# A change to a kernel

A Trainium2 kernel in raw Bass for eight cores. Each change is traced through the code before it is run; then its result is given, and at the end why.

## The inputs

From the reference program:

~~~python
D_MODEL = 1024
BATCH = 8
SEQ = 2048
DEPTH = 1
HEAD_DIM = 64
N_HEADS_A = 8
N_KV_A = 2
N_HEADS_B = 8
N_KV_B = 2
WIDTH_A = N_HEADS_A * HEAD_DIM
WIDTH_B = N_HEADS_B * HEAD_DIM
MIX_WIDTH = WIDTH_A + WIDTH_B
KV_A = N_KV_A * HEAD_DIM
KV_B = N_KV_B * HEAD_DIM
SPLIT_SIZES = (WIDTH_A, KV_A, KV_A, WIDTH_A, WIDTH_B, KV_B, KV_B, WIDTH_B)
IN_COLS = sum(SPLIT_SIZES)
Q_BLOCK = 128
WINDOW = 128
GRID_W = 64
ROPE_THETA = 10000.0
N_BUCKETS = 32
MAX_DISTANCE = 128
EPS = 1e-6
MASK_VALUE = -1e30
def setup_inputs(seed: int = 0) -> dict:
    key = jax.random.key(seed)
    ks = jax.random.split(key, 14)
    f32 = jnp.float32
    x = jax.random.normal(ks[0], (BATCH, SEQ, D_MODEL), f32)
    c = jax.random.normal(ks[1], (BATCH, D_MODEL), f32)
    w_ada = jax.random.normal(ks[2], (DEPTH, D_MODEL, 3 * D_MODEL), f32) * (0.3 * D_MODEL ** -0.5)
    b_ada = jax.random.normal(ks[3], (DEPTH, 3 * D_MODEL), f32) * 0.01
    g_pre = 1.0 + 0.05 * jax.random.normal(ks[4], (DEPTH, D_MODEL), f32)
    g_post = 1.0 + 0.05 * jax.random.normal(ks[5], (DEPTH, D_MODEL), f32)
    w_in = jax.random.normal(ks[6], (DEPTH, D_MODEL, IN_COLS), f32) * D_MODEL ** -0.5
    qn_a = 1.0 + 0.05 * jax.random.normal(ks[7], (DEPTH, HEAD_DIM), f32)
    kn_a = 1.0 + 0.05 * jax.random.normal(ks[8], (DEPTH, HEAD_DIM), f32)
    sink_b = jax.random.normal(ks[9], (DEPTH, N_HEADS_B), f32)
    w_out = jax.random.normal(ks[10], (DEPTH, MIX_WIDTH, D_MODEL), f32) * MIX_WIDTH ** -0.5
    rel_table = jax.random.normal(ks[11], (N_BUCKETS, N_HEADS_B), f32) * 0.5
    return {"x": x, "c": c, "w_ada": w_ada, "b_ada": b_ada, "g_pre": g_pre,
            "g_post": g_post, "w_in": w_in, "qn_a": qn_a, "kn_a": kn_a,
            "sink_b": sink_b, "w_out": w_out, "rel_table": rel_table}
~~~

## The kernel

This version passes the check below. Parts that the changes do not touch are left out, as marked.

~~~python
import contextlib
import numpy as np
import concourse.bass as bass
import concourse.mybir as mybir
from concourse.bass_utils import run_bass_kernel_spmd
F32 = mybir.dt.float32
BF16 = mybir.dt.bfloat16
AF = mybir.ActivationFunctionType
ALU = mybir.AluOpType
AX = mybir.AxisListType
S = 2048
D = 1024
NT = 16
KC = 8
# ... lines 15 to 46 left out
def build_program():
    nc = bass.Bass("TRN2", target_bir_lowering=False)
    def din(name, shape):
        return nc.dram_tensor(name, list(shape), F32, kind="ExternalInput").ap()
# ... lines 51 to 74 left out
    with contextlib.ExitStack() as stack:
        TOTAL_WORDS = 52880
        big = stack.enter_context(nc.sbuf_tensor("big", [128, TOTAL_WORDS], F32))
        psum = stack.enter_context(nc.psum_tensor("psum", [128, 8, 512], F32))
        def sem(name):
            return stack.enter_context(nc.semaphore(name))
# ... lines 81 to 92 left out
        o_X = region(1024)
# ... lines 94 to 99 left out
        def f32v(o, n, parts=slice(0, 128)):
            return big[parts, o:o + n]
        def bf16v(o, nwords, parts=slice(0, 128)):
            return big[parts, o:o + nwords].bitcast(BF16)
        hT = bf16v(o_hT, 8192).rearrange("p (k t) -> p k t", k=8)
        GT = bf16v(o_G, 8192).rearrange("p (k t) -> p k t", k=8)
        QKA = bf16v(o_QKA, 5120).rearrange("p (k t) -> p k t", k=5)
        QB = bf16v(o_QB, 4096).rearrange("p (k t) -> p k t", k=4)
        KB = bf16v(o_KB, 1024)
        V = bf16v(o_V, 2048).rearrange("p (b d) -> p b d", b=16)
        BT = f32v(o_BT, 3072).rearrange("p (h j) -> p h j", h=8)
        GG = f32v(o_GG, 1024)
        Wqkv = bf16v(o_W, 3584).rearrange("p (k n) -> p k n", k=8)
        wslot = [bf16v(o_W + i * 512, 512).rearrange("p (k n) -> p k n", k=8) for i in range(12)]
        woslot = [bf16v(o_W + i * 512, 512) for i in range(12)]
        wgate = bf16v(o_W + 7 * 512, 2048).rearrange("p (k n) -> p k n", k=8)
        grow = big[0:1, o_W + 1024:o_W + 2048]
        SLOT_KB, SLOT_QB, SLOT_GB = 7, (8, 9, 10, 11), (0, 1, 2, 3)
        SLOT_GA = (4, 5, 6, 4)
        SLOT_WO = (0, 1, 5, 6, 2, 3, 7, 8)
# ... lines 120 to 130 left out
        cact_bf = bf16v(small(4), 4)
# ... lines 132 to 141 left out
        sinkb = f32v(small(8), 8)
        nsink = f32v(small(8), 8)
        nm = f32v(small(128), 128)
        den = f32v(small(128), 128)
        es = f32v(small(128), 128)
        ones_f = f32v(small(128), 128)
# ... lines 148 to 162 left out
        oh = big[0:32, o_BT + 8:o_BT + 520]
        frow = big[0:8, o_BT + 520:o_BT + 1032]
        madd = big[0:8, o_BT + 1032:o_BT + 1544]
        PT = [bf16v(o_A + i * 512, 512).rearrange("p (u q) -> p u q", u=2) for i in range(4)]
# ... lines 167 to 172 stand in the diff
        ytile = [f32v(o_QKA + i * 1024, 1024) for i in range(3)]
        xr = [f32v(o_QB + i * 1024, 1024) for i in range(3)]
        junk5 = PT[0]
        def bank(b, parts=slice(0, 128)):
            return psum[parts, b, :]
        def bank_bf(b):
            return psum[:, b, :].bitcast(BF16)
        lo, hi = slice(0, 64), slice(64, 128)
        d_c, d_bada, d_gpre, d_gains, d_rope = sem("d_c"), sem("d_bada"), sem("d_gpre"), sem("d_gains"), sem("d_rope")
        d_rel, d_oh, d_madd, d_sink, d_cbf = sem("d_rel"), sem("d_oh"), sem("d_madd"), sem("d_sink"), sem("d_cbf")
        d_scr, d_bt, d_bgate, d_gpost = sem("d_scr"), sem("d_bt"), sem("d_bgate"), sem("d_gpost")
        d_wada = [sem(f"d_wada{i}") for i in range(4)]
        d_wgate = sem("d_wgate")
        d_xt = [sem(f"d_xt{i}") for i in range(NXT)]
        d_wqk, d_wv = sem("d_wqk"), sem("d_wv")
        d_slot = [sem(f"d_slot{i}") for i in range(12)]
        d_wo = [sem(f"d_wo{i}") for i in range(8)]
        d_shuf = [sem(f"d_shuf{i}") for i in range(12)]
        d_ptb = [sem(f"d_ptb{i}") for i in range(2)]
        d_xr = [sem(f"d_xr{i}") for i in range(3)]
        d_out = [sem(f"d_out{i}") for i in range(3)]
        s_init, s_cexp, s_cact, s_mod, s_a1 = sem("s_init"), sem("s_cexp"), sem("s_cact"), sem("s_mod"), sem("s_a1")
        s_sq1, s_ln1, s_rstd, s_xn, s_T, s_hT = sem("s_sq1"), sem("s_ln1"), sem("s_rstd"), sem("s_xn"), sem("s_T"), sem("s_hT")
        s_rtab, s_brow, s_frow, s_nsink = sem("s_rtab"), sem("s_brow"), sem("s_frow"), sem("s_nsink")
        s_rmm, s_rsq, s_rss, s_rln, s_rrq = sem("s_rmm"), sem("s_rsq"), sem("s_rss"), sem("s_rln"), sem("s_rrq")
# ... lines 198 to 204 stand in the diff
        s_bp0 = sem("s_bp0")
        s_y, s_ysq, s_yln, s_yrstd, s_yt, s_yadd = sem("s_y"), sem("s_ysq"), sem("s_yln"), sem("s_yrstd"), sem("s_yt"), sem("s_yadd")
        def rope_banks(r):
# ... lines 208 to 259 stand in the diff
            e.dma_start(out=c_sb, in_=cT_d).then_inc(d_c, 16)
            e.dma_start(out=badaT, in_=badaT_d).then_inc(d_bada, 16)
            e.dma_start(out=gpreT, in_=gpreT_d).then_inc(d_gpre, 16)
# ... lines 263 to 269 left out
            e.dma_start(out=sinkb, in_=bass.AP(sink_d.tensor, 0, [[0, 128], [1, 8]])).then_inc(d_sink, 16)
# ... lines 271 to 273 left out
            for nt in range(4):
                for tb in range(NXT + 4 * nt, min(NXT + 4 * nt + 4, NT)):
# ... lines 276 to 282 left out
                if nt == 2:
                    e.wait_ge(d_scr, 16)
                    e.dma_start(out=BT, in_=bass.AP(scr_t, 127, [[511, 128], [65536, 8], [1, 384]])).then_inc(d_bt, 16)
            e.dma_start(out=GG[0:1, :], in_=gpost_d).then_inc(d_gpost, 16)
            for n in range(NT):
                for hb in range(2):
                    e.wait_ge(s_bn, 2 * n + hb + 1)
                    if n == 0:
                        e.wait_ge(s_bp0, hb + 1)
# ... lines 292 to 299 stand in the diff
            for tb in range(NT):
                e.wait_ge(s_yadd, tb + 1)
                e.dma_start(out=out_v[tb], in_=ytile[tb % 3]).then_inc(d_out[tb % 3], 16)
                if tb + 3 < NT:
                    e.dma_start(out=xr[tb % 3], in_=x_v[tb + 3]).then_inc(d_xr[tb % 3], 16)
            for i in range(3):
                e.wait_ge(d_out[i], 16 * len(range(i, NT, 3)))
        def sp_shuffle(e, r, nt):
            tsl = slice(nt * 512, (nt + 1) * 512)
            st = stage[r % 2]
            e.wait_ge(s_rst, r + 1)
            for q in range(4):
                if r % 3 == 0:
                    d0 = 64 * (q % 2) + 32 * (q // 2)
                    e.dma_start(out=QKA[d0:d0 + 32, 4, tsl], in_=st[32 * q:32 * q + 32, 0, :]).then_inc(d_shuf[r], 16)
                else:
                    for s in range(2):
                        d0 = 64 * (q // 2) + 32 * s
                        e.dma_start(out=QKA[d0:d0 + 32, 2 * (r % 3 - 1) + q % 2, tsl], in_=st[32 * q:32 * q + 32, s, :]).then_inc(d_shuf[r], 16)
        def pool_program(e):
# ... lines 320 to 324 left out
            for i in range(5):
                e.dma_start(out=wslot[7 + i], in_=win_v[:, :, 896 + i * 128:1024 + i * 128]).then_inc(d_slot[7 + i], 16)
# ... lines 327 to 334 left out
            for i in range(4):
                e.dma_start(out=wslot[SLOT_GB[i]], in_=win_v[:, :, 2048 + i * 128:2176 + i * 128]).then_inc(d_slot[SLOT_GB[i]], 16)
                if i < 3:
                    e.dma_start(out=wslot[SLOT_GA[i]], in_=win_v[:, :, 1536 + i * 128:1664 + i * 128]).then_inc(d_slot[SLOT_GA[i]], 16)
            for n in range(NT):
# ... lines 340 to 353 stand in the diff
                    e.wait_ge(s_g2, 2)
                    for ch in range(4, 8):
                        e.dma_start(out=woslot[SLOT_WO[ch]], in_=wout_v[:, ch, :]).then_inc(d_wo[ch], 16)
        def pool_rope(e, r):
# ... lines 358 to 361 left out
            if r % 3 == 0:
                e.tensor_tensor(out=a[lo, 0, :], in0=a[lo, 0, :], in1=b[lo, 0, :], op=ALU.subtract).then_inc(s_radd, 1)
                e.wait_ge(s_radd, 2 * r + 1)
                e.tensor_tensor(out=a[hi, 0, :], in0=a[hi, 0, :], in1=b[hi, 0, :], op=ALU.add).then_inc(s_radd, 1)
            else:
                e.tensor_tensor(out=a[:, 0, :], in0=a[:, 0, :], in1=b[:, 0, :], op=ALU.subtract).then_inc(s_radd, 1)
                e.tensor_tensor(out=a[:, 1, :], in0=a[:, 1, :], in1=b[:, 1, :], op=ALU.add).then_inc(s_radd, 1)
        def pool_b_norm(e, n, hb):
            c0, c1 = keys(n)
            jsl = slice(128 * c0, 128 * c1)
            i0 = 8 * n + 4 * hb
            e.wait_ge(s_br, 2 * n + hb + 1)
            if n == 0:
                e.memset(P4[hb][:, :, 0:128], 0.0).then_inc(s_bp0, 1)
            if n >= 1:
                e.wait_ge(d_ptb[hb], 16 * n)
            e.tensor_tensor(out=P4[hb][:, :, jsl], in0=s4[hb][:, :, jsl], in1=den[:, i0:i0 + 4].unsqueeze(2).broadcast_to([128, 4, 128 * (c1 - c0)]),
                            op=ALU.mult).then_inc(s_bn, 1)
        def pe_program(e):
# ... lines 381 to 386 left out
            for cb in range(4):
                e.wait_ge(d_wada[cb], 16)
                for j in range(4):
                    fc = cb * 4 + j
                    for kc in range(KC):
                        mm = e.matmul(bank(7)[:, fc:fc + 1], wab[cb][:, kc, j * 128:(j + 1) * 128], cact_bf[:, kc:kc + 1],
                                      start=(kc == 0), stop=(kc == KC - 1))
                mm.then_inc(s_mod, 1)
            pe_transpose(e, 0, (2, 3))
            e.wait_ge(s_frow, 1)
            for nt in range(4):
# ... lines 398 to 409 left out
                else:
                    pe_pre(e, 0)
                    pe_rope_sum(e, r + 2)
                    for i in range(1, len(pre_jobs)):
# ... lines 414 to 434 stand in the diff
                pe_out(e, tb)
        def pe_transpose(e, nt, fills):
            for f in fills:
                tps = bank_bf(f % 2).rearrange("p (k t) -> p k t", k=2)
                if 4 * nt + f >= 2:
                    e.wait_ge(s_hT, 2 * (4 * nt + f - 1))
                for i in range(4):
                    e.wait_ge(s_xn, 4 * nt + i + 1)
                    for k in range(2):
                        kc = 2 * f + k
                        mm = e.transpose(tps[:, k, i * 128:(i + 1) * 128], xn[i][:, kc * 128:(kc + 1) * 128], ident_bf)
                mm.then_inc(s_T, 1)
        def pe_rope_proj(e, r, nt):
            ba, bb = rope_banks(r)
            tsl = slice(nt * 512, (nt + 1) * 512)
# ... lines 450 to 458 left out
            else:
                c0 = 128 + 256 * (r % 3 - 1)
                cols = ((ba, c0), (bb, c0 + 128))
            for b, c0 in cols:
                for kc in range(KC):
                    mm = e.matmul(bank(b), Wqkv[:, kc, c0:c0 + 128], hT[:, kc, tsl], start=(kc == 0), stop=(kc == KC - 1))
# ... lines 465 to 474 left out
        def pe_v(e, i):
# ... lines 476 to 478 left out
            if i >= 1:
                e.wait_ge(s_vev, i)
            for half in range(2):
                tb = 2 * i + half
                for kc in range(KC):
                    mm = e.matmul(bank(7)[:, half * 256:(half + 1) * 256], hT[:, kc, tb * 128:(tb + 1) * 128], Wqkv[:, kc, 640:896],
                                  start=(kc == 0), stop=(kc == KC - 1))
            mm.then_inc(s_v, 1)
        def pe_pre(e, i):
            k, j, nt = pre_jobs[i]
            slot = SLOT_KB if k == "kb" else SLOT_QB[j]
            if nt == 0:
                e.wait_ge(d_slot[slot], 16)
            if i < 2:
                e.wait_ge(s_hT, 32)
            if i >= 2:
                e.wait_ge(s_pfe, i - 1)
            for kc in range(KC):
                mm = e.matmul(bank(i % 2), wslot[slot][:, kc, :], hT[:, kc, nt * 512:(nt + 1) * 512], start=(kc == 0), stop=(kc == KC - 1))
            mm.then_inc(s_pf, 1)
        def pe_a_qk(e, i):
            hp, qc, kb = itersA[i]
            sL, sU = a_banks(i)
            if hp == 0 and qc == 0 and kb % 4 == 0:
                e.wait_ge(d_shuf[3 * (kb // 4)], 64)
# ... lines 504 to 510 stand in the diff
            if i >= 2:
                e.wait_ge(s_exp, i - 1)
            qsl, ksl = slice(qc * 512, (qc + 1) * 512), slice(kb * 128, (kb + 1) * 128)
            e.matmul(bank(sL), QKA[lo, 4, ksl], QKA[lo, hp, qsl], start=True, stop=True)
            e.matmul(bank(sU), QKA[hi, 4, ksl], QKA[hi, hp, qsl], start=True, stop=True).then_inc(s_qk, 1)
        def pe_a_pv(e, i):
            hp, qc, kb = itersA[i]
            g = i // NT
            pt = PT[i % 4]
            st, sp_ = (kb == 0), (kb == NT - 1)
            if i == 0:
                e.wait_ge(s_rt, n_rt(12))
                e.wait_ge(s_vev, 8)
            if kb == 0 and g >= 1:
                e.wait_ge(s_apc, 2 * g)
            e.wait_ge(s_exp, i + 1)
            e.matmul(bank(OB1, lo), V[:, kb, 0:64], pt[:, 0, :], start=st, stop=sp_)
# ... lines 528 to 608 stand in the diff
            if tb % 4 == 0:
                e.wait_ge(s_ap, 6 * (13 + tb // 4))
                e.wait_ge(s_bo, min(tb + 4, NT))
            if tb < 2:
                e.wait_ge(s_exp, nA - 1 + tb)
            if tb >= 2:
                e.wait_ge(s_yt, tb - 1)
            for n in range(2):
                for ch in range(8):
                    mm = e.matmul(bank(b0 + n), GT[:, ch, tb * 128:(tb + 1) * 128], woslot[SLOT_WO[ch]][:, n * 512:(n + 1) * 512],
                                  start=(ch == 0), stop=(ch == 7))
            mm.then_inc(s_y, 1)
        def act_program(e):
            e.wait_ge(d_c, 16)
            e.activation(out=e_sb, in_=c_sb, func=AF.Exp, scale=-1.0).then_inc(s_cexp, 1)
            e.wait_ge(s_init, 6)
            act_x(e, 0)
            for nt in range(4):
# ... lines 627 to 633 left out
                act_rope_sq(e, r + 2)
                act_rope_rq(e, r + 1)
                act_v(e, 2 * nt + 1)
# ... lines 637 to 653 stand in the diff
                e.wait_ge(s_y, tb + 1)
                e.activation(out=junk5, in_=yps, func=AF.Square, accum_out=ss5[:, tb:tb + 1]).then_inc(s_ysq, 1)
                e.wait_ge(s_ysq, tb + 1)
                e.activation(out=rstd5[:, tb:tb + 1], in_=ss5[:, tb:tb + 1], func=AF.Ln, scale=1.0 / D, bias=4 * EPS).then_inc(s_yln, 1)
                e.wait_ge(s_yln, tb + 1)
                e.activation(out=rstd5[:, tb:tb + 1], in_=rstd5[:, tb:tb + 1], func=AF.Exp, scale=-0.5).then_inc(s_yrstd, 1)
        def act_x(e, nt):
            for tb in range(4 * nt, 4 * nt + 4):
# ... lines 662 to 664 left out
                e.activation(out=junk, in_=xt[tb % NXT], func=AF.Square, accum_out=ss1[:, tb:tb + 1]).then_inc(s_sq1, 1)
            bsl = slice(4 * nt, 4 * nt + 4)
            e.wait_ge(s_sq1, 4 * nt + 4)
            e.activation(out=rstd1[:, bsl], in_=ss1[:, bsl], func=AF.Ln, scale=1.0 / D, bias=EPS).then_inc(s_ln1, 1)
            e.wait_ge(s_ln1, nt + 1)
            e.activation(out=rstd1[:, bsl], in_=rstd1[:, bsl], func=AF.Exp, scale=-0.5).then_inc(s_rstd, 1)
# ... lines 671 to 679 left out
        def act_rope_rq(e, r):
# ... lines 681 to 683 left out
            e.activation(out=rq[r % 2], in_=bank(6), func=AF.Ln, scale=1.0 / 64, bias=EPS).then_inc(s_rln, 1)
            e.wait_ge(s_rln, r + 1)
            e.activation(out=rq[r % 2], in_=rq[r % 2], func=AF.Exp, scale=-0.5).then_inc(s_rrq, 1)
        def act_v(e, i):
            e.wait_ge(s_v, i + 1)
            e.activation(out=V[:, 2 * i:2 * i + 2, :], in_=bank(7).rearrange("p (b d) -> p b d", b=2), func=AF.Copy).then_inc(s_vev, 1)
        def act_pre(e, i):
            k, j, nt = pre_jobs[i]
            tsl = slice(nt * 512, (nt + 1) * 512)
            e.wait_ge(s_pf, i + 1)
            if i == 0:
                e.wait_ge(s_xn, NT)
            e.activation(out=KB[:, tsl] if k == "kb" else QB[:, j, tsl], in_=bank(i % 2), func=AF.Copy).then_inc(s_pfe, 1)
        def act_a_exp(e, i):
            sL, sU = a_banks(i)
            e.wait_ge(s_qk, i + 1)
            if i == 0:
                e.wait_ge(s_rt, n_rt(12))
            if i >= 4:
# ... lines 703 to 725 stand in the diff
            e.memset(ones_f, 1.0).then_inc(s_init, 1)
            e.memset(ss1, 0.0).then_inc(s_init, 1)
            e.memset(ss5, 0.0).then_inc(s_init, 1)
            e.memset(den, 0.0).then_inc(s_init, 1)
            e.memset(nm, 0.0).then_inc(s_init, 1)
            e.wait_ge(s_cexp, 1)
            e.tensor_scalar(out=e_sb, in0=e_sb, scalar1=1.0, scalar2=1.0, op0=ALU.add, op1=ALU.mult).then_inc(s_cact, 1)
# ... lines 733 to 737 left out
            e.tensor_copy(out=cact_bf, in_=cact_f).then_inc(s_cact, 1)
            dve_xn(e, 0)
            e.wait_ge(d_sink, 16)
            e.tensor_scalar(out=nsink, in0=sinkb, scalar1=-1.0, scalar2=1.0, op0=ALU.mult, op1=ALU.mult).then_inc(s_nsink, 1)
            e.wait_ge(s_brow, 1)
            e.wait_ge(d_madd, 16)
            e.scalar_tensor_tensor(out=frow, in0=bank(6, slice(0, 8)), scalar=8.0, in1=madd, op0=ALU.mult, op1=ALU.add).then_inc(s_frow, 1)
# ... lines 745 to 747 left out
            e.tensor_tensor(out=modT, in0=bank(7)[:, 0:16], in1=badaT[:, 0:16], op=ALU.add).then_inc(s_a1, 1)
            e.wait_ge(s_a1, 1)
            e.scalar_tensor_tensor(out=a1, in0=modT[:, 8:16], scalar=1.0, in1=gpreT, op0=ALU.add, op1=ALU.mult).then_inc(s_a1, 1)
# ... lines 751 to 764 left out
                dve_rope_out(e, r + 2)
            e.wait_ge(s_rst, 12)
            e.wait_ge(d_shuf[10], 128)
# ... lines 768 to 799 stand in the diff
                e.wait_ge(s_yrstd, tb + 1)
                if tb >= 3:
                    e.wait_ge(d_out[yi], 16 * (tb // 3))
                e.scalar_tensor_tensor(out=ytile[yi].rearrange("p (u q) -> p u q", u=2), in0=psum[:, b0:b0 + 2, :], scalar=rstd5[:, tb:tb + 1],
                                       in1=GG.rearrange("p (u q) -> p u q", u=2), op0=ALU.mult, op1=ALU.mult).then_inc(s_yt, 1)
                e.wait_ge(s_yt, tb + 1)
                e.wait_ge(d_xr[yi], 16 * (tb // 3 + 1))
                e.tensor_tensor(out=ytile[yi], in0=ytile[yi], in1=xr[yi], op=ALU.add).then_inc(s_yadd, 1)
        def dve_xn(e, nt):
            e.wait_ge(s_rstd, nt + 1)
            if nt >= 1:
                e.wait_ge(s_T, 4 * nt)
            for i in range(4):
                tb = 4 * nt + i
                e.tensor_scalar_mul(out=xn[i], in0=xt[tb % NXT], scalar1=rstd1[:, tb:tb + 1]).then_inc(s_xn, 1)
        def dve_hT(e, nt):
            for kc in range(KC):
                if kc % 2 == 0:
                    e.wait_ge(s_T, 4 * nt + kc // 2 + 1)
                src = bank_bf((kc // 2) % 2).rearrange("p (k t) -> p k t", k=2)
                e.tensor_scalar(out=hT[:, kc, nt * 512:(nt + 1) * 512], in0=src[:, kc % 2, :], scalar1=a1[:, kc:kc + 1], scalar2=modT[:, kc:kc + 1],
                                op0=ALU.mult, op1=ALU.add).then_inc(s_hT, 1)
        def dve_rope_t(e, r, nt):
            ba, bb = rope_banks(r)
            tsl = slice(nt * 512, (nt + 1) * 512)
# ... lines 825 to 830 left out
            if r % 3 == 0:
                g = gains[:, 2:3]
                e.scalar_tensor_tensor(out=a[:, 0, :], in0=bank(ba), scalar=g, in1=cosT[:, tsl], op0=ALU.mult, op1=ALU.mult).then_inc(s_rt, 1)
                e.scalar_tensor_tensor(out=b[lo, 0, :], in0=bank(ba, hi), scalar=g[hi], in1=sinT[hi, tsl], op0=ALU.mult, op1=ALU.mult).then_inc(s_rt, 1)
                e.scalar_tensor_tensor(out=b[hi, 0, :], in0=bank(ba, lo), scalar=g[lo], in1=sinT[lo, tsl], op0=ALU.mult, op1=ALU.mult).then_inc(s_rt, 1)
            else:
# ... lines 837 to 839 left out
                e.scalar_tensor_tensor(out=a[:, 1, :], in0=bank(bb), scalar=gs, in1=cosT[:, tsl], op0=ALU.mult, op1=ALU.mult).then_inc(s_rt, 1)
                e.scalar_tensor_tensor(out=b[:, 1, :], in0=bank(ba), scalar=gf, in1=sinT[:, tsl], op0=ALU.mult, op1=ALU.mult).then_inc(s_rt, 1)
# ... lines 842 to 850 left out
        def dve_a_copy(e, g):
            e.wait_ge(s_pv, NT * (g + 1))
            if g >= 1:
                e.wait_ge(s_ap, 6 * g)
            e.tensor_copy(out=Rs, in_=bank(OB2)).then_inc(s_apc, 1)
            e.tensor_copy(out=Os, in_=bank(OB1)).then_inc(s_apc, 1)
        def dve_a_recip(e, g, k):
            qsl = slice(128 * k, 128 * k + 128)
            if k == 0:
                e.wait_ge(s_apc, 2 * g + 2)
            e.reciprocal(out=Rs[:, qsl], in_=Rs[:, qsl]).then_inc(s_ap, 1)
        def dve_a_post(e, g):
# ... lines 863 to 909 stand in the diff
            e.wait_ge(s_bex, 4 * k + 4)
            e.wait_ge(s_bes, k + 1)
            e.tensor_tensor(out=den[:, i0:i0 + 4], in0=den[:, i0:i0 + 4], in1=es[:, i0:i0 + 4], op=ALU.add).then_inc(s_bden, 1)
            e.wait_ge(s_bden, k + 1)
            e.reciprocal(out=den[:, i0:i0 + 4], in_=den[:, i0:i0 + 4]).then_inc(s_br, 1)
        def dve_b_out(e, n):
# ... lines 916 to 923 stand in the diff
            def _(e):
                sp_program(e)
            @block.gpsimd
            def _(e):
                pool_program(e)
            @block.tensor
            def _(e):
                pe_program(e)
            @block.scalar
            def _(e):
                act_program(e)
            @block.vector
            def _(e):
# ... lines 937 to 939 left out
def _host_inputs(x, c, w_ada, b_ada, g_pre, g_post, w_in, qn_a, kn_a, sink_b, w_out, rel_table):
# ... lines 941 to 955 left out
    qa, ka, va, ga = w_in[:, 0:512], w_in[:, 512:640], w_in[:, 640:768], w_in[:, 768:1280]
    qb, kb, vb, gb = w_in[:, 1280:1792], w_in[:, 1792:1920], w_in[:, 1920:2048], w_in[:, 2048:2560]
# ... lines 958 to 1002 left out
~~~

## The check

Each version is built for the chip and then run in the instruction-level simulator with its race detector on. The run must end, and the outputs must be finite and agree with the reference within bounds. A version can fail by a data race, a semaphore race, a deadlock, NaN or inf, wrong values, a read of memory that it has not written, or a refusal by the build. The simulator fills memory that was never written with NaN and refuses most reads of bytes that still belong to an earlier tile. The race detector takes semaphore waits and drains, with what follows from them, as order. Queue order serves between TensorE's matmuls and transposes, except in the row-tile case below; on another engine it does not order a compute instruction's write after an earlier compute instruction's read, whatever the distance. It also counts as data races, when nothing orders them, two engines on one PSUM bank and 32-partition quadrant, reads included; two matmuls from different row tiles of one tiling mode into one bank and quadrant; and two Pool instructions in which different Q7 cores both read or both write the same 16 partitions, the cores being counted from each operand's start partition. A wait on an engine's compute instruction covers its earlier compute instructions. Most reads of SBUF or PSUM bytes last written under another tensor's name are refused, padding included.

## Change 1, to the kernel above

~~~diff
--- before.py
+++ after.py
@@ -167,6 +167,7 @@
         Os = f32v(o_A + 2048, 512)
         Rs = f32v(o_A + 2560, 512)
         etmp = [f32v(o_A + 3072 + i * 512, 512) for i in range(2)]
+        xg = [f32v(o_X + i * 512, 512) for i in range(2)]
         s4 = [f32v(o_B + i * 1536, 1536).rearrange("p (h j) -> p h j", h=4) for i in range(2)]
         P4 = [bf16v(o_B + 3072 + i * 768, 768).rearrange("p (h j) -> p h j", h=4) for i in range(2)]
         PTB = [bf16v(o_B + 4608 + i * 1536, 1536).rearrange("p (b q) -> p b q", b=24) for i in range(2)]
@@ -198,7 +199,7 @@
         s_rt, s_radd, s_rst = sem("s_rt"), sem("s_radd"), sem("s_rst")
         s_v, s_vev, s_pf, s_pfe = sem("s_v"), sem("s_vev"), sem("s_pf"), sem("s_pfe")
         s_qk, s_exp, s_pv, s_apc, s_ap = sem("s_qk"), sem("s_exp"), sem("s_pv"), sem("s_apc"), sem("s_ap")
-        s_f, s_kq, s_tanh, s_gt = sem("s_f"), sem("s_kq"), sem("s_tanh"), sem("s_gt")
+        s_f, s_fev, s_tanh, s_gt = sem("s_f"), sem("s_fev"), sem("s_tanh"), sem("s_gt")
         s_g1, s_gr, s_g2, s_gg = sem("s_g1"), sem("s_gr"), sem("s_g2"), sem("s_gg")
         s_bqk, s_ttr, s_bts, s_bex, s_bes = sem("s_bqk"), sem("s_ttr"), sem("s_bts"), sem("s_bex"), sem("s_bes")
         s_bden, s_br, s_bn, s_bpv, s_bo = sem("s_bden"), sem("s_br"), sem("s_bn"), sem("s_bpv"), sem("s_bo")
@@ -208,52 +209,49 @@
             return (2, 3) if r % 2 == 0 else (4, 5)
         def n_rt(r):
             return 11 * (r // 3) + (0, 3, 7)[r % 3]
-        pre_jobs = [("kb", 0, 0), ("qb", 0, 0), ("qb", 1, 0), ("qb", 2, 0), ("qb", 3, 0), ("kb", 0, 1)]
+        pre_jobs = [("kb", 0, 0), ("qb", 0, 0), ("qb", 1, 0), ("qb", 2, 0), ("qb", 3, 0), ("kb", 0, 1), ("kb", 0, 2), ("kb", 0, 3)]
+        NP = len(pre_jobs)
         itersA = [(hp, qc, kb) for hp in range(4) for qc in range(4) for kb in range(NT)]
         nA = len(itersA)
         def a_banks(i):
             return (0, 1) if i % 2 == 0 else (2, 3)
         OB1, OB2 = 4, 5
-        aux = [[] for _ in range(nA)]
+        nM = nA // 2
+        others = [("gb", 3, 0)]
+        for nt in range(1, 4):
+            others += [("qb", j, nt) for j in range(4)] + [("gb", j, nt) for j in range(4)]
+        work = [[] for _ in range(nM + 1)]
+        feats = []
+        def place(m, job):
+            feats.append(job)
+            work[m].append(job + (0,))
+            work[m + 1].append(job + (1,))
         for G in range(16):
-            b = 16 * G
-            for j in range(4):
-                aux[b + 2 * j].append(("bqk", G, j))
-            if G >= 1:
-                aux[b + 3].append(("bpv", G - 1, 0))
-            aux[b + 8].append(("ga", G // 4, G % 4))
-        for j in range(4):
-            aux[(10, 11, 13, 14)[j]].append(("gb", j, 0))
-        for nt in range(1, 4):
-            todo = ([("kb", 0, nt + 1)] if nt < 3 else []) + [("qb", j, nt) for j in range(4)] + [("gb", j, nt) for j in range(4)]
-            for k, job in enumerate(todo):
-                aux[16 * (4 * nt - 3 + k // 3) + 10 + 2 * (k % 3)].append(job)
-        for n in range(2):
-            aux[16 * (12 + n) + 10].append(("g1", n, 0))
-            aux[16 * (12 + n) + 12].append(("g2", n, 0))
-        aux[nA - 1].append(("bpv", NT - 1, 0))
-        jobs = [(i, k, a, b) for i in range(nA) for k, a, b in aux[i]]
-        number = {}
-        count = {}
-        before = {}
-        bank_of = {}
-        last_in = {6: None, 7: None}
-        turn = 0
-        for i, k, a, b in jobs:
-            kind = "kq" if k in ("kb", "qb") else "g" if k in ("ga", "gb") else k
-            number[(k, a, b)] = count.get(kind, 0)
-            count[kind] = count.get(kind, 0) + 1
-            if k not in ("bqk", "bpv", "g1", "g2"):
-                number[("f", k, a, b)] = count.get("f", 0)
-                count["f"] = count.get("f", 0) + 1
-            if k == "bqk":
-                before[(k, a, b)] = (last_in[6], last_in[7])
-                last_in[6] = last_in[7] = (k, a, b)
-            else:
-                bank_of[(k, a, b)] = 6 + turn
-                before[(k, a, b)] = last_in[6 + turn]
-                last_in[6 + turn] = (k, a, b)
-                turn = 1 - turn
+            m0 = 8 * G
+            if G == 0:
+                place(m0, ("gb", 0, 0))
+                place(m0 + 2, ("gb", 1, 0))
+            else:
+                for k in range(2):
+                    if 2 * (G - 1) + k < len(others):
+                        place(m0 + 2 * k, others[2 * (G - 1) + k])
+            if G == 13:
+                work[m0 + 2].append(("g1", 0, 0, 0))
+                work[m0 + 3].append(("g2", 0, 0, 0))
+            if G == 14:
+                work[m0].append(("g1", 1, 0, 0))
+                work[m0 + 1].append(("g2", 1, 0, 0))
+            place(m0 + 4, ("ga", G // 4, G % 4))
+            if G == 0:
+                place(m0 + 6, ("gb", 2, 0))
+            else:
+                work[m0 + 7].append(("bpv", G - 1, 0, 0))
+        work[nM].append(("bpv", NT - 1, 0, 0))
+        number = {job: k for k, job in enumerate(feats)}
+        gates = [job for job in feats if job[0] in ("ga", "gb")]
+        gate_number = {job: k for k, job in enumerate(gates)}
+        in_bank6 = [w[0:3] for ws in work for w in ws if w[3] == 0]
+        order6 = {job: k for k, job in enumerate(in_bank6)}
         def keys(n):
             return (1 if n == 0 else 0), (2 if n == NT - 1 else 3)
         def sp_program(e):
@@ -292,8 +290,8 @@
                     if n >= 2:
                         e.wait_ge(s_bpv, n - 1)
                     e.dma_start_transpose(out=PTB[n % 2][:, 12 * hb:12 * hb + 12, :], in_=P4[hb].rearrange("p h j -> p (h j)")).then_inc(d_ptb[hb], 16)
-                if n == 11:
-                    e.wait_ge(s_gt, number[("gb", 3, 3)] + 1)
+                if n == 12:
+                    e.wait_ge(s_fev, number[("gb", 3, 3)] + 1)
                     e.dma_start(out=grow, in_=bgate_d).then_inc(d_bgate, 16)
             for tb in range(3):
                 e.dma_start(out=xr[tb], in_=x_v[tb]).then_inc(d_xr[tb], 16)
@@ -340,14 +338,15 @@
                 for hb in range(2):
                     pool_b_norm(e, n, hb)
                 if n == 4:
-                    e.wait_ge(s_f, number[("f", "ga", 0, 3)] + 1)
+                    e.wait_ge(s_f, number[("ga", 0, 3)] + 1)
                     e.dma_start(out=wslot[SLOT_GA[3]], in_=win_v[:, :, 1920:2048]).then_inc(d_slot[SLOT_GA[3]], 16)
                 if n == 11:
-                    e.wait_ge(s_f, number[("f", "gb", 3, 3)] + 1)
+                    e.wait_ge(s_f, number[("qb", 3, 3)] + 1)
                     e.dma_start(out=wgate, in_=wada_v[:, :, 2048:2560]).then_inc(d_wgate, 16)
+                if n == 12:
+                    e.wait_ge(s_f, number[("gb", 3, 3)] + 1)
                     for ch in range(4):
                         e.dma_start(out=woslot[SLOT_WO[ch]], in_=wout_v[:, ch, :]).then_inc(d_wo[ch], 16)
-                if n == 12:
                     e.wait_ge(s_g1, 1)
                     e.dma_start(out=wgate, in_=wada_v[:, :, 2560:3072]).then_inc(d_wgate, 16)
                 if n == 14:
@@ -414,21 +413,23 @@
                         pe_pre(e, i)
             pe_a_qk(e, 0)
             pe_a_qk(e, 1)
-            for i in range(nA):
-                if i + 2 < nA:
-                    pe_a_qk(e, i + 2)
-                pe_a_pv(e, i)
-                for k, a, b in aux[i]:
-                    if k == "bqk":
-                        pe_b_qk(e, a, b)
-                    elif k == "bpv":
+            for m in range(nM + 1):
+                if m + 1 < nM:
+                    pe_a_qk(e, 2 * m + 2)
+                    pe_a_qk(e, 2 * m + 3)
+                if m < nM:
+                    pe_b_qk(e, m // 8, m % 8)
+                    pe_a_pv(e, 2 * m)
+                    pe_a_pv(e, 2 * m + 1)
+                for k, a, b, part in work[m]:
+                    if k == "bpv":
                         pe_b_pv(e, a)
                     elif k == "g1":
                         pe_gate(e, a)
                     elif k == "g2":
                         pe_gate_bcast(e, a)
                     else:
-                        pe_feat(e, k, a, b)
+                        pe_feat(e, k, a, b, part)
             for ch in range(8):
                 e.wait_ge(d_wo[ch], 16)
             for tb in range(NT):
@@ -504,7 +505,7 @@
             if hp % 2 == 0 and kb == 0:
                 e.wait_ge(d_shuf[3 * qc + 1 + hp // 2], 128)
             if i == 0:
-                e.wait_ge(s_pfe, 6)
+                e.wait_ge(s_pfe, NP)
             if i == 1:
                 e.wait_ge(s_rt, n_rt(11))
                 e.wait_ge(s_rsq, 11)
@@ -528,81 +529,69 @@
             e.matmul(bank(OB1, hi), V[:, kb, 64:128], pt[:, 1, :], start=st, stop=sp_)
             e.matmul(bank(OB2, lo), ones_bf, pt[:, 0, :], start=st, stop=sp_)
             e.matmul(bank(OB2, hi), ones_bf, pt[:, 1, :], start=st, stop=sp_).then_inc(s_pv, 1)
-        def pe_wait_aux_bank(e, job, b):
-            prev = before[job][b - 6] if job[0] == "bqk" else before[job]
-            if prev is None:
-                if b == 6:
-                    e.wait_ge(s_rln, 12)
-                else:
-                    e.wait_ge(s_vev, 8)
-            elif prev[0] == "bqk":
-                e.wait_ge(s_ttr, 2 * number[prev] + b - 5)
-            elif prev[0] == "bpv":
-                e.wait_ge(s_bo, number[prev] + 1)
-            elif prev[0] == "g1":
-                e.wait_ge(s_gr, 2 * number[prev] + 1)
-            elif prev[0] == "g2":
-                e.wait_ge(s_gg, number[prev] + 1)
-            elif prev[0] in ("kb", "qb"):
-                e.wait_ge(s_kq, number[prev] + 1)
-            else:
-                e.wait_ge(s_gt, number[prev] + 1)
-        def pe_feat(e, k, j, nt):
-            b = bank_of[(k, j, nt)]
-            if k == "kb":
-                slot = SLOT_KB
-            elif k == "qb":
+        def pe_wait_bank6(e, job):
+            k = order6[job]
+            if k == 0:
+                e.wait_ge(s_rln, 12)
+                return
+            kind, a, b = in_bank6[k - 1]
+            if kind == "bpv":
+                e.wait_ge(s_bo, a + 1)
+            elif kind == "g1":
+                e.wait_ge(s_gr, 2 * a + 1)
+            elif kind == "g2":
+                e.wait_ge(s_gg, a + 1)
+            else:
+                e.wait_ge(s_fev, number[(kind, a, b)] + 1)
+        def pe_feat(e, k, j, nt, part):
+            if k == "qb":
                 slot = SLOT_QB[j]
             elif k == "gb":
                 slot = SLOT_GB[j]
-                if nt == 0:
+                if nt == 0 and part == 0:
                     e.wait_ge(d_slot[slot], 16)
             else:
                 slot = SLOT_GA[j]
-                if nt == 0:
+                if nt == 0 and part == 0:
                     e.wait_ge(d_slot[slot], 32 if j == 3 else 16)
-            pe_wait_aux_bank(e, (k, j, nt), b)
+            if part == 0:
+                pe_wait_bank6(e, (k, j, nt))
+            for kc in range(4 * part, 4 * part + 4):
+                mm = e.matmul(bank(6), wslot[slot][:, kc, :], hT[:, kc, nt * 512:(nt + 1) * 512], start=(kc == 0), stop=(kc == KC - 1))
+            if part == 1:
+                mm.then_inc(s_f, 1)
+        def pe_gate(e, n):
+            e.wait_ge(d_wgate, 16 * (n + 1))
+            pe_wait_bank6(e, ("g1", n, 0))
             for kc in range(KC):
-                mm = e.matmul(bank(b), wslot[slot][:, kc, :], hT[:, kc, nt * 512:(nt + 1) * 512], start=(kc == 0), stop=(kc == KC - 1))
-            mm.then_inc(s_f, 1)
-        def pe_gate(e, n):
-            b = bank_of[("g1", n, 0)]
-            e.wait_ge(d_wgate, 16 * (n + 1))
-            pe_wait_aux_bank(e, ("g1", n, 0), b)
-            for kc in range(KC):
-                mm = e.matmul(bank(b, slice(0, 1)), cact_bf[:, kc:kc + 1], wgate[:, kc, :], start=(kc == 0), stop=(kc == KC - 1))
+                mm = e.matmul(bank(6, slice(0, 1)), cact_bf[:, kc:kc + 1], wgate[:, kc, :], start=(kc == 0), stop=(kc == KC - 1))
             mm.then_inc(s_g1, 1)
         def pe_gate_bcast(e, n):
-            b = bank_of[("g2", n, 0)]
-            pe_wait_aux_bank(e, ("g2", n, 0), b)
+            pe_wait_bank6(e, ("g2", n, 0))
             e.wait_ge(s_gr, 2 * n + 2)
-            e.matmul(bank(b), ones_f[0:1, :], grow[:, n * 512:(n + 1) * 512], start=True, stop=True).then_inc(s_g2, 1)
-        def pe_b_qk(e, n, j):
+            e.matmul(bank(6), ones_f[0:1, :], grow[:, n * 512:(n + 1) * 512], start=True, stop=True).then_inc(s_g2, 1)
+        def pe_b_qk(e, n, h):
+            j, parts = 2 * (h // 4) + h % 2, (lo, hi)[(h // 2) % 2]
             c0, c1 = keys(n)
-            w = 128 * (c1 - c0)
             ksl = slice(128 * (n - 1 + c0), 128 * (n - 1 + c1))
             qsl = slice(128 * n, 128 * (n + 1))
-            pe_wait_aux_bank(e, ("bqk", n, j), 6)
-            pe_wait_aux_bank(e, ("bqk", n, j), 7)
-            if j == 0:
-                if n == 0:
-                    e.wait_ge(s_pfe, 6)
-                if n % 4 == 0 and n >= 4:
-                    e.wait_ge(s_kq, number[("qb", 3, n // 4)] + 1)
-                if n in (7, 11):
-                    e.wait_ge(s_kq, number[("kb", 0, (n + 1) // 4)] + 1)
-            e.matmul(bank(6)[:, 0:w], QB[lo, j, qsl], KB[lo, ksl], start=True, stop=True)
-            e.matmul(bank(7)[:, 0:w], QB[hi, j, qsl], KB[hi, ksl], start=True, stop=True).then_inc(s_bqk, 1)
+            if n == 0 and h == 0:
+                e.wait_ge(s_pfe, NP)
+                e.wait_ge(s_vev, 8)
+            else:
+                e.wait_ge(s_ttr, 8 * n + h)
+            if h == 0 and n % 4 == 0 and n >= 4:
+                e.wait_ge(s_fev, number[("qb", 3, n // 4)] + 1)
+            e.matmul(bank(7)[:, 0:128 * (c1 - c0)], QB[parts, j, qsl], KB[parts, ksl], start=True, stop=True).then_inc(s_bqk, 1)
         def pe_b_pv(e, n):
-            b = bank_of[("bpv", n, 0)]
             c0, c1 = keys(n)
             pt = PTB[n % 2].rearrange("p (g u j c) q -> p g u j c q", g=2, u=2, j=2)
-            pe_wait_aux_bank(e, ("bpv", n, 0), b)
+            pe_wait_bank6(e, ("bpv", n, 0))
             for hb in range(2):
                 e.wait_ge(d_ptb[hb], 16 * (n + 1))
             for c in range(c0, c1):
                 for u, parts in ((0, lo), (1, hi)):
-                    mm = e.matmul(bank(b, parts), V[:, n - 1 + c, 128 + 64 * u:192 + 64 * u], pt[:, :, u, :, c, :], start=(c == c0), stop=(c == c1 - 1))
+                    mm = e.matmul(bank(6, parts), V[:, n - 1 + c, 128 + 64 * u:192 + 64 * u], pt[:, :, u, :, c, :], start=(c == c0), stop=(c == c1 - 1))
             mm.then_inc(s_bpv, 1)
         def pe_out(e, tb):
             b0 = 0 if tb % 2 == 0 else 2
@@ -637,17 +626,15 @@
                 act_rope_rq(e, r + 2)
             for i in range(len(pre_jobs)):
                 act_pre(e, i)
-            for i in range(nA + 4):
-                if i < nA:
-                    act_a_exp(e, i)
-                if 2 <= i < nA + 2:
-                    for k, a, b in aux[i - 2]:
-                        if k in ("ga", "gb"):
+            for m in range(nM + 1):
+                if m < nM:
+                    act_a_exp(e, 2 * m)
+                    act_a_exp(e, 2 * m + 1)
+                if m >= 1:
+                    act_b_exp(e, (m - 1) // 8, (m - 1) % 8)
+                    for k, a, b, part in work[m - 1]:
+                        if k in ("ga", "gb") and part == 1:
                             act_tanh(e, k, a, b)
-                if 3 <= i < nA + 3:
-                    for k, a, b in aux[i - 3]:
-                        if k == "bqk":
-                            act_b_exp(e, a, b)
             for tb in range(NT):
                 b0 = 0 if tb % 2 == 0 else 2
                 yps = psum[:, b0:b0 + 2, :]
@@ -703,23 +690,20 @@
                 e.wait_ge(s_pv, i - 3)
             e.activation(out=PT[i % 4], in_=psum[:, sL:sL + 2, :], func=AF.Exp, scale=0.125).then_inc(s_exp, 1)
         def act_tanh(e, k, j, nt):
-            m = number[(k, j, nt)]
-            e.wait_ge(s_f, number[("f", k, j, nt)] + 1)
-            if m >= 2:
-                e.wait_ge(s_gt, m - 1)
-            e.activation(out=etmp[m % 2], in_=bank(bank_of[(k, j, nt)]), func=AF.Tanh, scale=0.5).then_inc(s_tanh, 1)
-        def act_b_exp(e, n, j):
-            hb, jj = j // 2, j % 2
+            g = gate_number[(k, j, nt)]
+            e.wait_ge(s_fev, number[(k, j, nt)] + 1)
+            if g >= 2:
+                e.wait_ge(s_gt, g - 1)
+            e.activation(out=etmp[g % 2], in_=xg[g % 2], func=AF.Tanh, scale=0.5).then_inc(s_tanh, 1)
+        def act_b_exp(e, n, h):
             c0, c1 = keys(n)
             jsl = slice(128 * c0, 128 * c1)
-            i0 = 8 * n + 4 * hb
-            e.wait_ge(s_ttr, 2 * (4 * n + j) + 2)
-            for u in range(2):
-                h = 2 * u + jj
-                e.activation(out=s4[hb][:, h, jsl], in_=s4[hb][:, h, jsl], func=AF.Exp, scale=-1.0, bias=nm[:, i0 + h:i0 + h + 1],
-                             accum_out=den[:, i0 + h:i0 + h + 1]).then_inc(s_bex, 1)
-            if jj == 1:
-                e.wait_ge(s_bts, 2 * n + hb + 1)
+            t = s4[h // 4][:, h % 4, jsl]
+            e.wait_ge(s_ttr, 8 * n + h + 1)
+            e.activation(out=t, in_=t, func=AF.Exp, scale=-1.0, bias=nm[:, 8 * n + h:8 * n + h + 1], accum_out=den[:, 8 * n + h:8 * n + h + 1]).then_inc(s_bex, 1)
+            if h % 4 == 3:
+                i0 = 8 * n + h - 3
+                e.wait_ge(s_bts, 2 * n + h // 4 + 1)
                 e.activation(out=es[:, i0:i0 + 4], in_=es[:, i0:i0 + 4], func=AF.Exp).then_inc(s_bes, 1)
         def dve_program(e):
             e.memset(ones_bf, 1.0).then_inc(s_init, 1)
@@ -768,32 +752,30 @@
             e.wait_ge(d_shuf[11], 128)
             e.wait_ge(d_bt, 16)
             e.wait_ge(s_nsink, 1)
-            for i in range(nA + 6):
-                g, kb = i // NT, i % NT
-                if i < nA and kb == NT - 1:
-                    dve_a_copy(e, g)
-                if i < nA:
-                    for k, a, b in aux[i]:
-                        if k == "bqk":
-                            dve_b_scores(e, a, b)
-                        elif k == "bpv":
-                            dve_b_out(e, a)
-                        elif k == "g1":
-                            dve_gate_row(e, a)
-                        elif k == "g2":
-                            dve_gate_copy(e, a)
-                        elif k in ("kb", "qb"):
-                            dve_kq(e, k, a, b)
-                        else:
-                            dve_gt(e, k, a, b)
-                if g >= 1 and kb < 4:
-                    dve_a_recip(e, g - 1, kb)
-                if g >= 1 and kb == 4:
-                    dve_a_post(e, g - 1)
-                if 5 <= i < nA + 5:
-                    for k, a, b in aux[i - 5]:
-                        if k == "bqk" and b % 2 == 1:
-                            dve_b_den(e, a, b // 2)
+            for m in range(nM + 5):
+                G, k8 = m // 8, m % 8
+                if m < nM:
+                    dve_b_scores(e, G, k8)
+                if m < nM and k8 == 7:
+                    dve_a_copy(e, G)
+                for k, a, b, part in (work[m] if m <= nM else ()):
+                    if k == "bpv":
+                        dve_b_out(e, a)
+                    elif k == "g1":
+                        dve_gate_row(e, a)
+                    elif k == "g2":
+                        dve_gate_copy(e, a)
+                    elif part == 1:
+                        dve_feat(e, k, a, b)
+                if G >= 1 and k8 < 4:
+                    dve_a_recip(e, G - 1, k8)
+                if G >= 1 and k8 == 4:
+                    dve_a_post(e, G - 1)
+                for k, a, b, part in (work[m - 2] if 2 <= m <= nM + 2 else ()):
+                    if k in ("ga", "gb") and part == 1:
+                        dve_gt(e, k, a, b)
+                if m >= 2 and m - 2 < nM and (m - 2) % 4 == 3:
+                    dve_b_den(e, (m - 2) // 8, ((m - 2) % 8) // 4)
             for tb in range(NT):
                 b0 = 0 if tb % 2 == 0 else 2
                 yi = tb % 3
@@ -863,47 +845,49 @@
             hp, qc = g // 4, g % 4
             qsl = slice(qc * 512, (qc + 1) * 512)
             e.wait_ge(s_ap, 6 * g + 4)
-            e.wait_ge(s_gt, number[("ga", hp, qc)] + 1)
+            e.wait_ge(s_gt, gate_number[("ga", hp, qc)] + 1)
             e.tensor_tensor(out=Rs, in0=Rs, in1=GT[:, hp, qsl], op=ALU.mult).then_inc(s_ap, 1)
             e.wait_ge(s_ap, 6 * g + 5)
             e.tensor_tensor(out=GT[:, hp, qsl], in0=Os, in1=Rs, op=ALU.mult).then_inc(s_ap, 1)
-        def dve_kq(e, k, j, nt):
+        def dve_feat(e, k, j, nt):
             tsl = slice(nt * 512, (nt + 1) * 512)
-            e.wait_ge(s_f, number[("f", k, j, nt)] + 1)
-            e.tensor_copy(out=KB[:, tsl] if k == "kb" else QB[:, j, tsl], in_=bank(bank_of[(k, j, nt)])).then_inc(s_kq, 1)
+            e.wait_ge(s_f, number[(k, j, nt)] + 1)
+            if k == "qb":
+                e.tensor_copy(out=QB[:, j, tsl], in_=bank(6)).then_inc(s_fev, 1)
+            else:
+                g = gate_number[(k, j, nt)]
+                if g >= 2:
+                    e.wait_ge(s_gt, g - 1)
+                e.tensor_copy(out=xg[g % 2], in_=bank(6)).then_inc(s_fev, 1)
         def dve_gt(e, k, j, nt):
-            m = number[(k, j, nt)]
-            ch = j if k == "ga" else 4 + j
-            e.wait_ge(s_tanh, m + 1)
-            e.scalar_tensor_tensor(out=GT[:, ch, nt * 512:(nt + 1) * 512], in0=etmp[m % 2], scalar=1.0, in1=bank(bank_of[(k, j, nt)]),
+            g = gate_number[(k, j, nt)]
+            e.wait_ge(s_tanh, g + 1)
+            e.scalar_tensor_tensor(out=GT[:, j if k == "ga" else 4 + j, nt * 512:(nt + 1) * 512], in0=etmp[g % 2], scalar=1.0, in1=xg[g % 2],
                                    op0=ALU.add, op1=ALU.mult).then_inc(s_gt, 1)
         def dve_gate_row(e, n):
             nsl = slice(n * 512, (n + 1) * 512)
             e.wait_ge(d_bgate, 16)
             e.wait_ge(d_gpost, 16)
             e.wait_ge(s_g1, n + 1)
-            e.tensor_tensor(out=grow[:, nsl], in0=bank(bank_of[("g1", n, 0)], slice(0, 1)), in1=grow[:, nsl], op=ALU.add).then_inc(s_gr, 1)
+            e.tensor_tensor(out=grow[:, nsl], in0=bank(6, slice(0, 1)), in1=grow[:, nsl], op=ALU.add).then_inc(s_gr, 1)
             e.wait_ge(s_gr, 2 * n + 1)
             e.tensor_tensor(out=grow[:, nsl], in0=grow[:, nsl], in1=GG[0:1, nsl], op=ALU.mult).then_inc(s_gr, 1)
         def dve_gate_copy(e, n):
             e.wait_ge(s_g2, n + 1)
-            e.tensor_copy(out=GG[:, n * 512:(n + 1) * 512], in_=bank(bank_of[("g2", n, 0)])).then_inc(s_gg, 1)
-        def dve_b_scores(e, n, j):
-            hb, jj = j // 2, j % 2
+            e.tensor_copy(out=GG[:, n * 512:(n + 1) * 512], in_=bank(6)).then_inc(s_gg, 1)
+        def dve_b_scores(e, n, h):
+            hb = h // 4
             c0, c1 = keys(n)
             jsl = slice(128 * c0, 128 * c1)
-            e.wait_ge(s_bqk, 4 * n + j + 1)
-            if n >= 1:
+            e.wait_ge(s_bqk, 8 * n + h + 1)
+            if n >= 1 and h % 4 == 0:
                 e.wait_ge(s_bn, 2 * (n - 1) + hb + 1)
-            for u in range(2):
-                h = 2 * u + jj
-                col = 4 * hb + h
-                e.tensor_tensor_reduce(out=s4[hb][:, h, jsl], in0=bank(6 + u)[:, 0:128 * (c1 - c0)], in1=BT[:, col, jsl], scale=-0.125,
-                                       scalar=nsink[:, col:col + 1], op0=ALU.add, op1=ALU.min, accum_out=nm[:, 8 * n + col:8 * n + col + 1]).then_inc(s_ttr, 1)
-            if jj == 1:
-                i0 = 8 * n + 4 * hb
-                e.wait_ge(s_ttr, 2 * (4 * n + j) + 2)
-                e.tensor_tensor(out=es[:, i0:i0 + 4], in0=nm[:, i0:i0 + 4], in1=sinkb[:, 4 * hb:4 * hb + 4], op=ALU.add).then_inc(s_bts, 1)
+            e.tensor_tensor_reduce(out=s4[hb][:, h % 4, jsl], in0=bank(7)[:, 0:128 * (c1 - c0)], in1=BT[:, h, jsl], scale=-0.125,
+                                   scalar=nsink[:, h:h + 1], op0=ALU.add, op1=ALU.min, accum_out=nm[:, 8 * n + h:8 * n + h + 1]).then_inc(s_ttr, 1)
+            if h % 4 == 3:
+                i0 = 8 * n + h - 3
+                e.wait_ge(s_ttr, 8 * n + h + 1)
+                e.tensor_tensor(out=es[:, i0:i0 + 4], in0=nm[:, i0:i0 + 4], in1=sinkb[:, h - 3:h + 1], op=ALU.add).then_inc(s_bts, 1)
         def dve_b_den(e, n, hb):
             i0 = 8 * n + 4 * hb
             k = 2 * n + hb
@@ -916,8 +900,8 @@
             nsl = slice(128 * n, 128 * (n + 1))
             e.wait_ge(s_bpv, n + 1)
             if n % 4 == 0:
-                e.wait_ge(s_gt, number[("gb", 3, n // 4)] + 1)
-            e.tensor_tensor(out=GT[:, 4:8, nsl], in0=bank(bank_of[("bpv", n, 0)]).rearrange("p (j q) -> p j q", j=4), in1=GT[:, 4:8, nsl],
+                e.wait_ge(s_gt, gate_number[("gb", 3, n // 4)] + 1)
+            e.tensor_tensor(out=GT[:, 4:8, nsl], in0=bank(6).rearrange("p (j q) -> p j q", j=4), in1=GT[:, 4:8, nsl],
                             op=ALU.mult).then_inc(s_bo, 1)
         with nc.Block() as block:
             @block.sync
~~~

### Trace

1. Hunks in order.
- `xg`: two 512-word F32 tiles over `o_X` (1024 words).
- `s_kq` becomes `s_fev`.
- `pre_jobs` grows to 8 (`NP`). The `aux` schedule becomes `work[0..128]` with `nM = 128`; feature jobs split into parts 0 and 1; bank 6 order comes from `order6`.
- SP: `grow` load moves to n == 12 and waits on `s_fev`.
- Pool: waits renumbered; `woslot` loads for ch 0-3 move to n == 12.
- PE: loop over m, two A iterations per step, one B head per step. All feature, gate and bpv work goes to bank 6, B scores to bank 7.
- `s_pfe` wait becomes NP; PE helpers rewritten.
- ACT: loop over m; `act_tanh` reads `xg`; `act_b_exp` handles one head.
- DVE: loop over m up to nM + 4; `dve_feat`, `dve_gt`, `dve_b_scores`, `dve_b_out` rewritten.

2. Is `xg` legal and free? It lies on `o_X`, whose other users are partly left out. The first write is `dve_feat` after `s_f`, which follows `pe_a_qk(0)` with `e.wait_ge(s_pfe, NP)`, and `act_pre` sits after all of ACT's phase-1 work on its queue. `e.tensor_copy(out=xg[g % 2]...)` fills a tile before tanh reads it, since tanh waits on `s_fev`. Reuse: for g >= 2, `s_gt >= g - 1` means gate g-2 has finished, and that gate waited on `s_tanh`. On the printed lines this closes.

3. Do bank 6 jobs interleave inside a split accumulation? G = 0 places parts at m = 0/1, 2/3, 4/5, 6/7. A middle G = 5 has 40/41, 42/43, 44/45, and bpv(4) at 47. `others` has 1 + 24 = 25 jobs, so at G = 13 index 24 = (gb, 3, 3) takes 104/105, g1 is 106, g2 107, ga 108/109, bpv 111. At G = 14, g1 is 112, g2 113, ga 116/117. No job lands between the two parts of another. The matmuls issued between them go to banks 0-5 and 7, so the `start` of another group does not touch bank 6's written-bits; the Trainium skill limits that clear to the bank containing the output. `order6` follows this same sequence.

4. Bank 7 takes lo and hi row tiles in turn: heads 0, 1 lo, 2, 3 hi. Does nothing but queue order separate them? `e.wait_ge(s_ttr, 8 * n + h)` makes each matmul wait for the previous head's DVE read, which itself waited on `s_bqk`. The pair is ordered by semaphores. The first waits for `s_vev >= 8`, covering the V evacuation.

5. Head mapping. Formerly bank 6 + u, job j, gave column 4·(j//2) + 2u + j%2. Now j = 2·(h//4) + h%2 and the half is (h//2)%2, so h = 4, 5 give j = 2, 3 lo and h = 6, 7 give j = 2, 3 hi: the same columns of BT, `nsink` and `nm`. Values agree.

6. Slot reuse. `wgate` covers slots 7-10 and waits on `s_f` of (qb, 3, 3), `others[20]` at G = 11, after every KB and earlier QB use. `grow` covers slots 2, 3 and waits for (gb, 3, 3). WO chunks 0-3 use slots 0, 1, 5, 6; the last reader of 5 and 6 is ga(2, 3) at G = 11, before (gb, 3, 3) at G = 13. Each is covered by its PE completion count.

7. Counts across the middle. `b_out(4)` at m = 47 needs gt of (gb, 3, 1) = `others[8]`, placed at m = 40, part 1 at 41, gt on DVE at 43: earlier. `b_qk` for n = 4 needs `s_fev` of (qb, 3, 1), placed at 24. `dve_a_post(g)` at 8(g+1)+4 needs the gate made at 8g+7. `s4` reuse needs `s_bn` of the previous block: its den is on DVE at 8(n-1)+4·hb+5 = 8n+4·hb-3, before the score at 8n+4·hb. These follow forward order.

8. The B softmax tail. When does DVE reach each `dve_b_den`? The condition is `m - 2 < nM and (m - 2) % 4 == 3`, so den(n, 1) runs at m = 8n + 9. `dve_b_out(n)` for n < 15 comes from `work[8 * (n + 1) + 7]`, m = 8n + 15, six steps later. For n = 0: den at 9, out at 15. For n = 14: den at 121, out at 127.

9. The last block differs: `work[nM].append(("bpv", NT - 1, 0, 0))` puts bpv(15) at m = 128, while den(15, 1) is at 8·15 + 9 = 129. Does DVE really execute out(15) first? At m = 128, `work[m] if m <= nM` includes index 128, so `dve_b_out(e, 15)` is issued, with `e.wait_ge(s_bpv, n + 1)`, that is 16. At that step (m - 2) % 4 = 126 % 4 = 2, so no den is issued. Den(15, 1) is issued only in the following trip.

10. What raises `s_bpv` to 16? PE's `pe_b_pv(15)`, which first executes `e.wait_ge(d_ptb[hb], 16 * (n + 1))` = 256 for hb = 0 and 1. `d_ptb[1]` gets 16 per block, so 256 needs the transpose of (15, 1). SP issues that after `e.wait_ge(s_bn, 2 * n + hb + 1)` = 32. Pool raises `s_bn` to 32 in `pool_b_norm(15, 1)`, after `e.wait_ge(s_br, 32)`. The 32nd `s_br` comes from the reciprocal in `dve_b_den(15, 1)`, k = 31. That instruction stands behind the blocked wait on DVE's queue, and the Trainium skill states that VectorE's queue is strict FIFO. The cycle is DVE wait on `s_bpv` → PE → SP's DMA → Pool → DVE. No other printed instruction increments any of these.

11. Could a count have a surplus that frees the cycle? `s_br` is incremented once per den: 31 dens before m = 129 (the last, den(15, 0), at m = 125), so it stands at 31. `s_bn` stands at 31 and `d_ptb[1]` at 240. The earlier schedule put block 15's scores at i = 240 to 246 and den at i - 5, so at most 251, before out at 255; the order was inverted by this change.

12. Remaining tail: g1(1) at 112 needs `d_wgate >= 32`, sent by Pool at n == 12 after g1(0) at 106; `s_g2 >= 2` from step 113 is met before Pool n = 15. No further cycle there.

13. Weighing: the printed lines show no race, and data order holds up to m = 127. The circular wait at m = 128 occurs on every schedule, before any output row is computed. The forecast is that the kernel stops there with DVE, PE, SP and Pool waiting on each other.

Verdict before the run: it deadlocks (chance of passing: 3 in 100).

### Result

The version deadlocked.

~~~text
DeadlockException: Deadlock detected!
simulate(): machine quiescent with 5 timeline(s) still parked — deadlock:
  Core 0: PL waits for DVE, DVE waits for PE, PE waits for SP, SP waits for PL.
  Core 0: PL is stuck at I-507 (EventSemaphore, just before kernel.py:377): s_br (Sem214) is 31 and must be >= 32. DVE I-7139 (Reciprocal, kernel.py:898) would add 1, but comes 9 instructions after I-7130, where DVE is stuck.
  Core 0: DVE is stuck at I-7130 (EventSemaphore, just before kernel.py:904): s_bpv (Sem216) is 15 and must be >= 16. PE I-4205 (Matmult, kernel.py:594) would add 1, but comes 4 instructions after I-4201, where PE is stuck.
  Core 0: PE is stuck at I-4201 (EventSemaphore, just before kernel.py:594): d_ptb1 (Sem161) is 240 and must be >= 256. SP I-273 (DmaTransposeAnt, kernel.py:292) would add 16, but comes 2 instructions after I-271, where SP is stuck.
  Core 0: SP is stuck at I-271 (EventSemaphore, just before kernel.py:292): s_bn (Sem215) is 31 and must be >= 32. PL I-509 (TensorTensor, kernel.py:377) would add 1, but comes 2 instructions after I-507, where PL is stuck.
  Core 0: ACT is stuck at I-5866 (EventSemaphore, just before kernel.py:642): s_y (Sem219) is 0 and must be >= 1. PE I-4232 (Matmult, kernel.py:607) would add 1, but comes 31 instructions after I-4201, where PE is stuck; 15 more instructions would add to it.
~~~

## Trying a fix

Steps 8 to 11 found this fault. DVE parks in `dve_b_out(15)` at `s_bpv` 15 of 16, ahead of the reciprocal that would raise `s_br` from 31 to 32. Pool's `s_bn` 31, SP and PE's `d_ptb1` 240 of 256 complete the cycle. The repair issues `dve_b_out(15)` after `dve_b_den(15, 1)`.

~~~diff
--- before.py
+++ after.py
@@ -759,5 +759,5 @@
                 if m < nM and k8 == 7:
                     dve_a_copy(e, G)
-                for k, a, b, part in (work[m] if m <= nM else ()):
+                for k, a, b, part in (work[m] if m < nM else ()):
                     if k == "bpv":
                         dve_b_out(e, a)
@@ -777,4 +777,5 @@
                 if m >= 2 and m - 2 < nM and (m - 2) % 4 == 3:
                     dve_b_den(e, (m - 2) // 8, ((m - 2) % 8) // 4)
+            dve_b_out(e, NT - 1)
             for tb in range(NT):
                 b0 = 0 if tb % 2 == 0 else 2
~~~

`work[128]` holds only bpv(15), so DVE loses nothing else. After the loop, den(15, 1) and the last A post-processing are issued and need no `s_bo`. `pe_out(12)` still waits for `s_bo` 16, which now comes just before DVE's output loop. Counts and space are unchanged. The output tail has not run yet, and the left-out users of `o_X` or `PT` could still hide a race; the printed waits cover their reuse. Chance of passing: 88 in 100.

The patched version passed the check.

The run confirms that the patched version ends without a reported race and with values in bounds; it was not run on a chip. The patch cures the fault, and both hunks are needed. It orders a little more than the fault needs: `dve_b_out(15)` now also follows the last reciprocals and `dve_a_post(15)`. PE still issues `pe_b_pv(15)` before its first `pe_out`, although `s_bo` 16 is first required at tb = 12. That call cannot move past `pe_out(2)` alone: `pe_out(2)` waits for `s_yt` 1, which DVE raises only after `dve_b_out(15)`, so DVE's call would have to move with it.

## Why change 1 failed

The rule comes from the code's waits and from the Trainium skill's strict FIFO VectorE queue: an instruction that stands behind an unmet wait cannot meet it. Before the change, the last B scores were at i = 246 and `aux[i - 5]` put their denominator at i = 251, ahead of the output at i = 255. A chip would hang as well (not run).

The trace in hindsight. The forecast before the first run was right, and steps 8 to 11 decided it.

Step 10 is false in "which first executes `e.wait_ge(d_ptb[hb], 16 * (n + 1))`": `pe_wait_bank6` comes first. Its predecessor in `in_bank6` is bpv(14), so it waits for `s_bo` 15, which DVE reaches at m = 127; the cycle stands. Step 11's "den at i - 5" has the sign wrong: `aux[i - 5]` puts the denominator five steps after the scores, as its own 251 shows. Step 6's "PE completion count" does not fit the `grow` load: that waits on `s_fev`, which DVE's copy raises after its own wait on `s_f`; the slots are free all the same.

Step 2 rested in part on left-out lines about `o_X`. The first result shows no race up to the deadlock; the patched version ran through the output loop to its end and none was reported.

To carry over. When a software-pipelined schedule is re-spaced, recompute the last block's trip numbers: each engine's producer of a chain must be issued before that engine's wait on the chain's end, and a tail placed by hand can break the order that holds for the other blocks.
